# A change to a kernel

A Trainium2 kernel in Tile. Each change is traced through the code before it is run; then its result is given, and at the end why.

## The inputs

From the reference program:

~~~python
D_MODEL = 1024
BATCH = 1
SEQ = 1024
DEPTH = 1
HEAD_DIM = 64
ROPE_THETA = 10000.0
EPS = 1e-6
ATTN_SCALE = HEAD_DIM ** -0.5
Q_BLOCK = 128
DSA_HEADS = 8
DSA_Q_RANK = 256
DSA_KV_RANK = 128
IDX_HEADS = 8
IDX_DIM = 64
IDX_SCALE = IDX_HEADS ** -0.5 * IDX_DIM ** -0.5
DSA_TOPK_MAX = 256
NSA_HEADS = 8
NSA_KV_HEADS = 2
NSA_GROUP = NSA_HEADS // NSA_KV_HEADS
CMP_BLOCK = 32
CMP_STRIDE = 16
SLC_BLOCK = 64
SLC_COUNT = 16
WINDOW = 512
FORCE_BONUS = 1e4
MIX_WIDTH = DSA_HEADS * HEAD_DIM + NSA_HEADS * HEAD_DIM
IN_SIZES = (DSA_Q_RANK, DSA_KV_RANK, IDX_DIM, IDX_HEADS,
            NSA_HEADS * HEAD_DIM, 3 * 2 * NSA_KV_HEADS * HEAD_DIM, NSA_HEADS * 3)
IN_WIDTH = sum(IN_SIZES)
MEM_LEN = 256
XATTN_HEADS = 4
XATTN_HEAD_DIM = 128
D_FF = 4 * D_MODEL
kernel_name = "hybrid_dsa_nsa_memory_block"
~~~

The reference program's inputs, by name, type and shape:

~~~text
x: float32 [1, 1024, 1024]
mem: float32 [1, 256, 1024]
norm1_g: float32 [1, 1024]
w_in: float32 [1, 1024, 1760]
dsa_cq_g: float32 [1, 256]
dsa_ckv_g: float32 [1, 128]
w_dsa_uq: float32 [1, 256, 512]
w_dsa_ukv: float32 [1, 128, 128]
w_idx_q: float32 [1, 256, 512]
idx_k_ln_g: float32 [1, 64]
idx_k_ln_b: float32 [1, 64]
dsa_qn_g: float32 [1, 64]
dsa_kn_g: float32 [1, 64]
nsa_cmp_pe: float32 [1, 2, 32, 64]
w_nsa_cmp: float32 [1, 2, 32, 64, 64]
nsa_qn_g: float32 [1, 64]
nsa_kn_g: float32 [1, 3, 64]
w_out: float32 [1, 1024, 1024]
norm2_g: float32 [1, 1024]
mem_norm_g: float32 [1, 1024]
w_xq: float32 [1, 1024, 512]
w_xk: float32 [1, 1024, 512]
w_xv: float32 [1, 1024, 512]
xq_norm_g: float32 [1, 128]
xk_norm_g: float32 [1, 128]
w_xo: float32 [1, 512, 1024]
norm3_g: float32 [1, 1024]
w_ff_in: float32 [1, 1024, 4096]
w_ff_out: float32 [1, 4096, 1024]
~~~

## The kernel

This version passes the check below. Parts that the changes do not touch are left out, as marked.

~~~python
import math
from contextlib import ExitStack, contextmanager
import numpy as np
import concourse.bass as bass
import concourse.tile as tile
from concourse import mybir
F32 = mybir.dt.float32
F32R = mybir.dt.float32r
BF16 = mybir.dt.bfloat16
U32 = mybir.dt.uint32
I32 = mybir.dt.int32
I16 = mybir.dt.int16
U16 = mybir.dt.uint16
AF = mybir.ActivationFunctionType
ALU = mybir.AluOpType
AX = mybir.AxisListType
PSUM = bass.MemoryType.PSUM
DRAM = bass.MemoryType.DRAM
P = 128
L = 1024
DM = 1024
NT = L // P
PARTS = ((0, 4), (4, 4))
EPS = 1e-6
BIG = 1e30
TOPK = 256
IDX_SCALE = 8 ** -0.5 * 64 ** -0.5
XSCALE = 128 ** -0.5
NCMP = 63
KG = 2
NS = 4
G = 3
RINGS = {
# ... lines 34 to 41 left out
PSUMS = {"p1": {"D": 4, "M": 3, "C": 1}, "main": {"S": 2, "PT": 2, "PV": 1, "D": 2, "M": 1}}
TAGS = {"p1": ("D", "M", "C"), "p2": ("D", "M", "D"), "dn": ("D", "M"), "d2": ("S", "PT"), "d3": ("D", "M")}
PLAN_HEAD = ("ag", "av")
PLAN_MAIN = ("ag",)
PLAN_TAIL = ("ag", "av")
SLC, WIN, DSA, IDX = 0, 2, 4, 5
_INS = ["x", "mem", "norm1_g", "w_in", "dsa_cq_g", "dsa_ckv_g", "w_dsa_uq", "w_dsa_ukv", "w_idx_q", "idx_k_ln_g",
# ... lines 49 to 74 left out
TC_ARGS = {"schedule_with_timeline_sim": True}
PACES = (1.5, 1.35, 1.35, 1.75, 1.75)
REST = 70.0
def drain(gen):
    for _ in gen:
        pass
# ... lines 81 to 94 left out
def until_first(ga, ta, gb, tb):
    da = db = 0.0
    while True:
        if da * tb <= db * ta:
            w = next(ga, None)
            if w is None:
                return
            da += w
        else:
            db += next(gb, None) or tb
        yield
def together(att, fill, projected):
# ... lines 107 to 109 left out
    while la:
        held = part > len(projected)
# ... lines 112 to 121 left out
        else:
# ... lines 123 to 127 left out
            elif la:
                tile_ = x[0]
                da += x[1]
def chain(*gens):
    for x in gens:
        yield from x
def alternate(*streams):
    streams = list(streams)
    i = 0
    while streams:
        i %= len(streams)
        w = next(streams[i], None)
        if w is None:
            streams.pop(i)
        else:
            i += 1
            yield w
def take(gen, amount):
    done = 0.0
    while done < amount:
        w = next(gen, None)
        if w is None:
            return
        done += w
        yield w
def build(nc, tc, I, C, out):
    v, s, g, te = nc.vector, nc.scalar, nc.gpsimd, nc.tensor
    ctx = ExitStack()
    W = {n: I[n][0] for n in I}
    cst = ctx.enter_context(tc.tile_pool(name="cst", bufs=1))
    dr = ctx.enter_context(tc.tile_pool(name="dr", bufs=1, space=DRAM))
    psum = {"pool": None, "n": None}
    at_pool = tc.tile_pool(name="at", bufs=1, side="right", reuse_waits="tile")
    at = at_pool.__enter__()
    sp_pool = tc.tile_pool(name="sp", bufs=1, side="right", reuse_waits="tile")
    srow = sp_pool.__enter__()
    pre_pool = tc.tile_pool(name="pre", bufs=1, reuse_waits="tile")
    pre = pre_pool.__enter__()
    p1_pool, p1_psum = tc.tile_pool(name="p1", bufs=1, reuse_waits="tile"), tc.tile_pool(name="ps1", bufs=1, space=PSUM)
    p1 = p1_pool.__enter__()
    psum.update(pool=p1_psum.__enter__(), n=PSUMS["p1"])
    def pst(tag, shape):
        return psum["pool"].tile(shape, F32, tag=tag, name="ps" + tag, bufs=psum["n"][tag],
                                 padded_shape=[P, 512 // int(np.prod(shape[2:]))] + list(shape[2:]))
    def ring(pool, tag, shape, dt=F32):
        n = RINGS[pool.name if isinstance(pool.name, str) else "dn"][tag]
        return pool.tile(shape, dt, tag=tag, name=tag, bufs=n)
    def row(ap):
        return ap[None, :]
    def const(name, shape, pool=cst):
        t = pool.tile(shape, F32, tag=name, name=name)
        nc.sync.dma_start(t, C[name])
        return t
    def const16(name, shape):
        t = at.tile(shape, BF16, tag=name, name=name)
        f = ring(p1, "x4", shape)
        nc.sync.dma_start(f, C[name])
        v.tensor_copy(t, f)
        return t
    def bcast(name, src, w):
        t = cst.tile([P, w], F32, tag=name, name=name)
        nc.sync.dma_start(t, src.to_broadcast([P, w]))
        return t
    def swap(x):
        return halves(x)[..., ::-1, :]
    def halves(x):
        if len(x.shape) == 2:
            return x.rearrange("p (j i) -> p j i", j=2)
        return x.rearrange("p h (j i) -> p h j i", j=2)
    def mm(o, a, b, start, stop):
        te.matmul(o, a, b, start=start, stop=stop)
    def small(pool, tag, w, dt=F32, bufs=2, p=P):
        return pool.tile([p, w], dt, tag=tag, name=tag, bufs=bufs)
    late = {"x": ring(p1, "x4", [P, DM])}
    nc.sync.dma_start(late["x"], I["x"][0, 0:P, :])
    ident = const("c_ident", [P, P])
    mhalf = cst.tile([P, 1], F32, tag="mhalf", name="mhalf")
    v.memset(mhalf, -0.5)
    def rsqrt_of(pool, ss, n, w, tag):
        ms = small(pool, tag + "ms", w)
        v.tensor_scalar(ms, ss, 1.0 / n, EPS, op0=ALU.mult, op1=ALU.add)
        r = small(pool, tag + "r", w)
        g.tensor_tensor(r, ms, mhalf[:, 0:1].to_broadcast([P, w]), op=ALU.pow)
        return r
    def split_ps(src, hi, lo):
        late["round"] = s.activation(hi, src, AF.Copy).ins
        late["split"] = v.tensor_tensor(lo, src, hi, op=ALU.subtract).ins
    plan = {"i": 0, "w": PLAN_MAIN}
    def split_w(raw, hi, lo, by=None):
        h, l = by or plan["w"][plan["i"] % len(plan["w"])]
        plan["i"] += 0 if by else 1
        if h == "a":
            s.activation(hi, raw, AF.Copy)
        elif h == "v":
            v.tensor_copy(hi, raw)
        else:
            g.tensor_scalar(hi, raw, 1.0, 1.0, op0=ALU.mult, op1=ALU.mult)
        (v if l == "v" else g).tensor_tensor(lo, raw, hi, op=ALU.subtract)
    def load_w(pool, shape, *srcs):
        raw = ring(pool, "wraw", shape)
        for dst, src in srcs:
            nc.sync.dma_start(dst(raw), src)
        hi, lo = ring(pool, "whi", shape, F32R), ring(pool, "wlo", shape, F32R)
        split_w(raw, hi, lo)
        return hi, lo
    made, behind = {}, []
    def keep_behind(n):
        while len(behind) > n:
            for dst, src in behind.pop(0):
                nc.sync.dma_start(dst, src.bitcast(F32))
    def keep_split(key, ws):
        kept = [dr.tile(list(w.shape), F32, tag=f"W{a}{key[0]}_{key[1]}", name=f"W{a}{key[0]}_{key[1]}") for a, w in enumerate(ws)]
        made[key] = kept
        behind.append(list(zip(kept, ws)))
        keep_behind(4)
    ORDER = {4: (0, 1), 0: (2, 0), 1: (1, 2), 5: (0, 1), 6: (2, 0), 2: (1, 2), 3: (1, 2)}
    def load_split(pool, chunk, h):
        where = ORDER[chunk][h]
        got = []
        for k in (2 * h, 2 * h + 1):
            srcs = made[chunk, k]
            if where == 0:
                both = pre.tile([P, 2, KG, 256], F32R, tag="w", name="w", bufs=2)
                ws = [both[:, a] for a in range(2)]
            else:
                ws = [ring(pool, ("whi", "wlo")[where - 1], list(src.shape), F32R) for src in srcs]
            for w, src in zip(ws, srcs):
                nc.sync.dma_start(w.bitcast(F32), src)
            got += [[w[:, i, :] for w in ws] for i in range(KG)]
        return got
    wholes = {"i": 0}
    def load_whole(pool, shape, *srcs):
        wholes["i"] += 1
        raw = ring(pool, ("whi", "wlo")[wholes["i"] % 2], shape)
        for dst, src in srcs:
            nc.sync.dma_start(dst(raw), src)
        return [raw]
    turns = {"i": 0}
    banks = {}
    def bank(pool, shape):
        turns["i"] += 1
        tags = banks[pool.name]
        return pst(tags[turns["i"] % len(tags)], shape)
    def to_T(pool, x_t, xs, nk, tags=None):
        for c in range(0, nk, 4):
            m = min(4, nk - c)
            turns["i"] += 1
            tag = tags[turns["i"] % len(tags)] if tags else TAGS[pool.name][1]
            pt = pst(tag, [P, m, P])
            for j in range(m):
                te.transpose(pt[:, j, :], x_t[:, (c + j) * P:(c + j + 1) * P], ident)
            if len(xs) == 2:
                split_ps(pt, xs[0][:, c:c + m, :], xs[1][:, c:c + m, :])
            elif c % 8 == 0:
                s.activation(xs[0][:, c:c + m, :], pt, AF.Copy)
            else:
                v.tensor_copy(xs[0][:, c:c + m, :], pt)
    def norm_T(pool, x_t, gb, xs):
        ss = small(at, "nss", 1)
        xn = ring(pool, "x4", [P, DM])
        s.activation(xn, x_t, AF.Square, accum_out=ss)
        r = rsqrt_of(at, ss, DM, 1, "n")
        v.scalar_tensor_tensor(xn, x_t, r[:, 0:1], gb, op0=ALU.mult, op1=ALU.mult)
        to_T(pool, xn, xs, DM // P)
    def norm_T2(pool, x_t, gb, xs, tags=None):
        ss = small(pool, "nss", 1)
        s.activation(xs[0], x_t.rearrange("p (k c) -> p k c", c=P), AF.Square, accum_out=ss)
        r = rsqrt_of(pool, ss, DM, 1, "n")
        for c in range(0, DM, 512):
            xn = ring(pool, "relu", [P, 512])
            v.scalar_tensor_tensor(xn, x_t[:, c:c + 512], r[:, 0:1], gb[c // 512], op0=ALU.mult, op1=ALU.mult)
            to_T(pool, xn, [x[:, c // P:c // P + 4] for x in xs], 4, tags)
    def weights(pool, xs, nk, wsrc, parts, chunk=None):
        w = sum(n for _, n in parts)
        if chunk is not None and (chunk, 0) in made:
            for h in range(nk // KG // 2):
                yield from load_split(pool, chunk, h)
            return
        for k0 in range(0, nk, KG):
            kn = min(KG, nk - k0)
            srcs, o = [], 0
            for c0, n in parts:
                srcs.append((lambda r, o=o, n=n: r[:, :, o:o + n],
                             wsrc[k0 * P:(k0 + kn) * P, c0:c0 + n].rearrange("(k p) n -> p k n", p=P)))
                o += n
            ws = load_w(pool, [P, kn, w], *srcs) if len(xs) == 2 else load_whole(pool, [P, kn, w], *srcs)
            if chunk is not None:
                keep_split((chunk, k0 // KG), ws)
            for k in range(kn):
                yield [x[:, k, :] for x in ws]
    def gemm(pool, xs, nk, nt, wsrc, chunks, consume, begun=None, keep=None):
        for ci, parts in enumerate(chunks):
            w = sum(n for _, n in parts)
            gr = begun[ci] if begun and ci < len(begun) else list(
                weights(pool, xs, nk, wsrc, parts, None if keep is None else keep + ci))
            for t in range(nt):
                pt = pst(TAGS[pool.name][0], [P, w])
                for k in range(nk):
                    if len(xs) == 1:
                        mm(pt, xs[0](t, k), gr[k][0], k == 0, k == nk - 1)
                        continue
                    wh, wl = gr[k]
                    xh, xl = xs[0](t, k), xs[1](t, k)
                    mm(pt, xh, wh, k == 0, False)
                    mm(pt, xh, wl, False, False)
                    mm(pt, xl, wh, False, k == nk - 1)
                consume(ci, t, pt)
                yield nk * (5 - len(xs)) * w / 2400.0
    def row_by_row(pool, xs, nk, nt, wsrc, chunks, consume):
        gs = [list(weights(pool, xs, nk, wsrc, parts)) for parts in chunks]
        for t in range(nt):
            for ci, (parts, gr) in enumerate(zip(chunks, gs)):
                yield from gemm(pool, [lambda _, k, x=x, t=t: x(t, k) for x in xs], nk, 1, wsrc, [parts],
                                lambda c, u, pt, ci=ci, t=t: consume(ci, t, pt), [gr])
    def xT(pool, nt, whole=False):
        parts = [pool.tile([P, DM // P, nt * P], F32 if whole else F32R, tag="x" + n, name="x" + n)
                 for n in ("h" if whole else "hl")]
        return (parts, [lambda t, k, x=x: x[:, k, t * P:(t + 1) * P] for x in parts],
                lambda t: [x[:, :, t * P:(t + 1) * P] for x in parts])
    def gain(pool, src, tag="x4"):
        gb = ring(pool, tag, [P, DM])
        nc.sync.dma_start(gb, row(src).to_broadcast([P, DM]))
        return gb
    def gain2(pool, src):
        gs = [ring(pool, "h", [P, 512]) for _ in range(2)]
        for i, gb in enumerate(gs):
            nc.sync.dma_start(gb, row(src[i * 512:(i + 1) * 512]).to_broadcast([P, 512]))
        return gs
    qraw = [[[dr.tile([P, n, 256], F32, tag=f"q{k}{t}{c}", name=f"q{k}{t}{c}") for c in range(2)] for t, n in PARTS]
            for k in range(3)]
    oT_dr = [[dr.tile([P, 4, P], F32, tag=f"o{t}{c}", name=f"o{t}{c}") for c in range(2)] for t in range(NT)]
    KX = [[dr.tile([P, 2, 256], F32R, tag=f"KX{a}{c}", name=f"KX{a}{c}") for c in range(2)] for a in range(2)]
    VX = [[dr.tile([P, 2, 256], F32R, tag=f"VX{a}{c}", name=f"VX{a}{c}") for c in range(2)] for a in range(2)]
    x2_dr = [dr.tile([P, DM], F32, tag=f"x2{t}", name=f"x2{t}") for t in range(NT)]
    ahead = {0: late["x"]}
    def load_x(x_t, t):
        return nc.sync.dma_start(x_t, I["x"][0, t * P:(t + 1) * P, :])
    def norm_ahead(pool):
        gb = gain(pool, W["norm1_g"])
        for t in range(4, 8):
            ss = small(at, "nss", 1)
            s.activation(ring(pool, "x4", [P, DM]), ahead[t], AF.Square, accum_out=ss)
            r = rsqrt_of(at, ss, DM, 1, "n")
            v.scalar_tensor_tensor(ahead[t], ahead[t], r[:, 0:1], gb, op0=ALU.mult, op1=ALU.mult)
            yield 1.0
    def constants(pool):
        pc, kg = [pool.tile([P, 512], F32, tag="pc", name="pc", bufs=2) for _ in range(2)]
        ctab, kg = pc[:, 384:512].rearrange("p (a d) -> p a d", d=64), kg.rearrange("p (a d) -> p a d", d=64)
        nc.sync.dma_start(pc[:, 0:256], row(W["dsa_cq_g"]).to_broadcast([P, 256]))
        nc.sync.dma_start(pc[:, 256:384], row(W["dsa_ckv_g"]).to_broadcast([P, 128]))
        nc.sync.dma_start(ctab[:, 0, :], C["c_ccos"])
        nc.sync.dma_start(ctab[:, 1, :], C["c_csin"])
        v.tensor_tensor(ctab[:, 0, :], ctab[:, 0, :], qg[:, 2, :], op=ALU.mult)
        v.tensor_tensor(ctab[:, 1, :], ctab[:, 1, :], qgs[:, 2, :], op=ALU.mult)
        for h, src in enumerate([W["nsa_kn_g"][1:2], W["nsa_kn_g"][1:2], W["nsa_kn_g"][2:3], W["nsa_kn_g"][2:3],
                                 row(W["dsa_kn_g"]), row(W["idx_k_ln_g"]), row(W["idx_k_ln_b"])]):
            nc.sync.dma_start(kg[:, h, :], src.to_broadcast([P, 64]))
        return pc, kg
    def project(pool, part, late, st):
        t0, nt = PARTS[part]
        whole = part > 0
        _, xf, xt_of = xT(pool, nt)
        begun = []
        if not whole:
            gb1 = ring(pool, "x4", [P, DM])
            s.dma_start(gb1, row(W["norm1_g"]).to_broadcast([P, DM]))
            ws = weights(pool, xf, DM // P, W["w_in"], [(968, 256)], 4)
            for t in range(1, nt):
                begun += [next(ws) for _ in range(KG)]
                ahead[t] = small(srow, "S", L, bufs=NS)
                load_x(ahead[t], t)
            begun += list(ws)
        for t in range(nt):
            if not whole:
                norm_T(pool, ahead.pop(t), gb1, xt_of(t))
                yield 1.0
        pe = late["pe"]
        cq = []
        ckv = [ring(pool, "c4", [P, nt, P], F32 if whole else F32R) for _ in xf[part:]]
        kraw = [ring(pool, "kraw", [P, 6, 64]) for t in range(nt)]
        KT = []
        pc, kg = late["small"] if whole else constants(pool)
        cqg, ckvg, ctab = pc[:, 0:256], pc[:, 256:384], pc[:, 384:512].rearrange("p (a d) -> p a d", d=64)
        lnb = kg[:, 6, :]
        qst = []
        def stage_q(k, c, t, pt):
            if t == 0:
                qst[:] = [ring(pool, "x4" if whole else "st", [P, nt, 256])]
            if k != 1 and t % 2 == part:
                v.tensor_copy(qst[0][:, t, :], pt)
            else:
                s.activation(qst[0][:, t, :], pt, AF.Copy)
            if t == nt - 1:
                nc.sync.dma_start(qraw[k][part][c], qst[0])
        def consume(ci, t, pt):
            T = t0 + t
            if ci in (0, 1):
                w = 256 if ci == 0 else 128
                gn = cqg if ci == 0 else ckvg
                ss = small(pool, "css", 1)
                raw = ring(pool, "relu", [P, 2, 256])
                s.activation(raw[:, 1, :w], pt[:, :w], AF.Square, accum_out=ss)
                s.activation(raw[:, 0, :w], pt[:, :w], AF.Copy)
                r = rsqrt_of(pool, ss, w, 1, "c")
                v.scalar_tensor_tensor(raw[:, 1, :w], raw[:, 0, :w], r[:, 0:1], gn, op0=ALU.mult, op1=ALU.mult)
                dst = [c[:, t, :, :] for c in cq] if ci == 0 else [c[:, t:t + 1, :] for c in ckv]
                to_T(pool, raw[:, 1, :], dst, w // P)
            if ci == 1:
                mu = small(pool, "mu", 1)
                v.tensor_reduce(mu, pt[:, 128:192], axis=AX.X, op=ALU.add)
                v.tensor_scalar(mu, mu, -1.0 / 64, None, op0=ALU.mult)
                v.tensor_scalar(kraw[t][:, IDX, :], pt[:, 128:192], mu[:, 0:1], None, op0=ALU.add)
                v.tensor_scalar(st["wi"][:, T, :], pt[:, 192:200], IDX_SCALE, None, op0=ALU.mult)
                s.activation(st["gi"][:, T, :], pt[:, 200:224], AF.Exp, scale=-1.0)
                v.tensor_scalar(st["gi"][:, T, :], st["gi"][:, T, :], 1.0, None, op0=ALU.add)
                v.reciprocal(st["gi"][:, T, :], st["gi"][:, T, :])
            if ci in (2, 3):
                stage_q(1, ci - 2, t, pt)
            if ci == 4:
                kd = ring(pool, "relu", [P, 4, 2, 64])
                s.activation(kd, pt.rearrange("p (a d) -> p a d", d=64)[:, :, None, :].to_broadcast([P, 4, 2, 64]), AF.Copy)
                p2 = pst("M", [P, 4, P])
                for a in range(4):
                    te.transpose(p2[:, a, :], kd[:, a, :, :].rearrange("p b d -> p (b d)"), ident)
                for kv in range(2):
                    src = p2[:, kv * 2:kv * 2 + 2, :]
                    s.activation(KT[kv][0:64, :, t * P:(t + 1) * P], src[0:64], AF.Copy)
                    v.tensor_copy(KT[kv][64:128, :, t * P:(t + 1) * P - 1], src[64:128, :, 1:])
            if ci in (5, 6):
                b = ci - 5
                V = st["V"][b]
                s.activation(kraw[t][:, 2 * b:2 * b + 2, :], pt[:, :128].rearrange("p (a d) -> p a d", d=64), AF.Copy)
                split_ps(pt[:, 128:256].rearrange("p (a d) -> p a d", d=64), V[:, T, :, 0, :], V[:, T, :, 1, :])
        def w_in(chunks, first, begun=None):
            return gemm(pool, xf, DM // P, nt, W["w_in"], chunks,
                        lambda ci, t, pt: consume(ci + first, t, pt), begun and [begun], first)
        def consume_kv(ci, t, pt):
            s.activation(kraw[t][:, DSA, :], pt[:, :64], AF.Copy)
            split_ps(pt[:, 64:128], st["Vd"][:, t0 + t, 0, :], st["Vd"][:, t0 + t, 1, :])
        def k_prep():
            for t in range(nt):
                T = t0 + t
                kr = kraw[t]
                ta = ring(pool, "relu", [P, 6, 64])
                s.activation(ta, kr, AF.Square)
                ss = small(pool, "kss", 6)
                v.tensor_reduce(ss, ta, axis=AX.X, op=ALU.add)
                r = rsqrt_of(pool, ss, 64, 6, "k")
                v.tensor_tensor(kr, kr, r[:, :, None].to_broadcast([P, 6, 64]), op=ALU.mult)
                g.tensor_tensor(kr, kr, kg[:, 0:6, :], op=ALU.mult)
                g.tensor_tensor(kr[:, IDX, :], kr[:, IDX, :], lnb, op=ALU.add)
                tb = ring(pool, "relu", [P, 6, 64])
                g.tensor_tensor(halves(ta), halves(kr), cos[:, T, None, None, :].to_broadcast([P, 6, 2, 32]), op=ALU.mult)
                v.tensor_tensor(halves(tb), swap(kr), halves(sin[:, T, :])[:, None, :, :].to_broadcast([P, 6, 2, 32]),
                                op=ALU.mult)
                kd = ring(pool, "x4", [P, 6, 2, 64])
                v.tensor_tensor(kd, ta[:, :, None, :].to_broadcast([P, 6, 2, 64]),
                                tb[:, :, None, :].to_broadcast([P, 6, 2, 64]), op=ALU.add)
                for h0, hn in ((0, 4), (4, 2)):
                    p2 = pst("M", [P, hn, P])
                    for h in range(hn):
                        te.transpose(p2[:, h, :], kd[:, h0 + h, :, :].rearrange("p b d -> p (b d)"), ident)
                    dst = st["K"][:, h0:h0 + hn, T * P:(T + 1) * P]
                    s.activation(dst, p2, AF.Copy)
                    v.tensor_tensor(dst[64:128], p2[64:128], dst[64:128], op=ALU.subtract)
                for u in range(4 if part + t == 0 else 0):
                    ahead[4 + u] = small(srow, "S", L, bufs=NS)
                    tc.keep_in_program_order(load_x(ahead[4 + u], 4 + u))
                yield 1.0
        KT += [ring(pool, "c8", [P, 2, nt * P + (0 if part else 16)]) for _ in range(2)]
        cq += [ring(pool, "c8", [P, nt, 2, P], F32 if whole else F32R) for _ in xf[part:]]
        for kv in range(0 if part else 2):
            p3 = pe[:, kv, :].rearrange("p (a l) -> p a l", a=2)
            g.tensor_copy(KT[kv][0:64, :, nt * P:], p3[0:64])
            g.tensor_copy(KT[kv][64:128, :, nt * P:nt * P + 15], p3[64:128, :, 1:])
        if whole:
            begun = late["first"] + load_split(pool, 4, 1)
        first = w_in([[(968, 256)]], 4, begun)
        for t in range(nt if whole else 0):
            to_T(pool, ahead.pop(t0 + t), xt_of(t), DM // P, ("M", "D"))
            yield 1.0
            if t > 0:
                yield next(first)
        yield from first
        yield from w_in([[(0, 256)], [(256, 200), (1736, 24)]], 0)
        pair_ = (w_in([[(1224, 256)], [(1480, 256)]], 5), compress(pool, part, KT, pe, st, ctab))
        yield from (alternate if part == 0 else chain)(*pair_)
        yield from gemm(pool, [lambda t, k, c=c: c[:, t, :] for c in ckv], 1, nt,
                        W["w_dsa_ukv"], [[(0, 128)]], consume_kv)
        if not whole:
            late["first"] = load_split(None, 4, 0)
            late["small"] = constants(pre)
        rows = memory_rows() if whole else None
        yield from alternate(w_in([[(456, 256)], [(712, 256)]], 2), k_prep())
        if not whole:
            late["q"] = pre.tile([P, 4, 64], F32, tag="q", name="q")
            nc.sync.dma_start(late["q"], qraw[1][0][0][:, 0, :].rearrange("p (h d) -> p h d", d=64))
            keep_behind(0)
        mem = memory(pool, rows) if whole else None
        if whole:
            next(mem)
        ups = chain(*[gemm(pool, [lambda t, k, c=c: c[:, t, k, :] for c in cq], 2, nt,
                           W[name], [[(0, 256)], [(256, 256)]],
                           lambda ci, t, pt, k=k: stage_q(k, ci, t, pt)) for k, name in ((0, "w_dsa_uq"), (2, "w_idx_q"))])
        yield from alternate(ups, take(mem, 4.0) if whole else norm_ahead(pool))
        if whole:
            yield from mem
    def compress(pool, part, KT, pe, st, ctab):
        t0, nt = PARTS[part]
        m0, nm = t0 * 8, nt * 8
        wc = W["w_nsa_cmp"].rearrange("k l d e -> k d l e")
        for kv in range(2):
            n = nm + (1 if part == 0 else 0)
            cp = pst(TAGS[pool.name][2], [P, 2, n])
            raw = ring(pool, "x4", [P, 8, 2, 64])
            for j in range(2):
                for odd in range(2):
                    nc.sync.dma_start(raw[odd * 64:odd * 64 + 64, :, j, :], wc[kv][:, j * 16 + odd:j * 16 + 16:2, :])
            for r in range(8):
                mm(cp, raw[:, r].rearrange("p j e -> p (j e)"), KT[kv][:, :, 2 * r::16], r == 0, r == 7)
            yield 1.0
            cb = st["cb"][kv]
            if part == 0:
                b1 = small(pool, "cb1", 1, p=64)
                s.activation(b1, cp[64:128, 1, nm:n], AF.Copy)
                v.tensor_tensor(cb, cp[0:64, 0, nm:n], b1, op=ALU.add)
            cT = st["cT"][kv]
            s.activation(cT[:, :, m0:m0 + nm], cp[0:64, :, 0:nm], AF.Identity, bias=cb[:, 0:1])
            c1 = ring(pool, "relu", [P, 2, nm])[0:64]
            s.activation(c1, cp[64:128, :, 0:nm], AF.Copy)
            skip = 1 if part == 0 else 0
            dst = cT[:, :, m0 + skip - 1:m0 + nm - 1]
            v.tensor_tensor(dst, dst, c1[:, :, skip:], op=ALU.add)
            p2 = pst("M", [P, P])
            if kv == 0:
                te.transpose(p2[:, 0:64], cT.rearrange("p a n -> p (a n)"), ident[0:64, 0:64])
                ta = ring(pool, "relu", [P, 6, 64])
                ss = small(pool, "kcss", 1)
                s.activation(ta[:, 0, :], p2[:, 0:64], AF.Copy)
                s.activation(ta[:, 1, :], p2[:, 0:64], AF.Square, accum_out=ss)
                r = rsqrt_of(pool, ss, 64, 1, "kc")
                v.tensor_tensor(ta[:, 1, :], ta[:, 0, :], ctab[:, 0, :], op=ALU.mult)
                v.tensor_tensor(halves(ta[:, 2, :]), swap(ta[:, 0, :]), halves(ctab[:, 1, :]), op=ALU.mult)
                v.tensor_tensor(ta[:, 1, :], ta[:, 1, :], ta[:, 2, :], op=ALU.add)
                kcd = ta[:, 4:6, :]
                v.tensor_scalar(kcd, ta[:, 1:2, :].to_broadcast([P, 2, 64]), r[:, 0:1], None, op0=ALU.mult)
                p3 = pst("M", [P, 2, 64])
                te.transpose(p3.rearrange("p a n -> p (a n)"), kcd.rearrange("p a n -> p (a n)"), ident)
                Kc = st["Kc"][part] = at.tile([P, 2, 64], F32R, tag="Kc", name="Kc", bufs=len(PARTS))
                s.activation(Kc, p3, AF.Copy)
                v.tensor_tensor(Kc[64:128], p3[64:128], Kc[64:128], op=ALU.subtract)
            else:
                Vc = st["Vc"][part] = at.tile([P, 2, 2, 64], F32R, tag="Vc", name="Vc", bufs=len(PARTS))
                c2 = ring(pool, "relu", [P, 2, 2, 64])[0:64]
                v.tensor_copy(c2, cT[:, :, None, :].to_broadcast([64, 2, 2, 64]))
                for gg in range(2):
                    te.transpose(p2[:, gg * 64:(gg + 1) * 64], c2[:, gg, :, :].rearrange("p b n -> p (b n)"), ident[0:64, 0:64])
                split_ps(p2.rearrange("p (a d) -> p a d", a=2), Vc[:, :, 0, :], Vc[:, :, 1, :])
            yield 1.0
    def part_of(t):
        return max(i for i, (a, _) in enumerate(PARTS) if a <= t)
    def q_prep(aw, t, kind, hg):
        part = part_of(t)
# ... lines 591 to 597 left out
        if kind == 2:
            A, B = cos[:, t, None, None, :].to_broadcast([P, 4, 2, 32]), sin[:, t, :]
        else:
# ... lines 601 to 603 left out
            A, B = halves(tab[:, 0, :])[:, None, :, :].to_broadcast([P, 4, 2, 32]), tab[:, 1, :]
# ... lines 605 to 616 left out
        qh = aw.tile([P, 4, P], F32R, tag=own[0], name=own[0], bufs=own[2])
        ql = aw.tile([P, 4, P], F32R, tag=own[1], name=own[1], bufs=own[2])
        p2 = pst("PT", [P, 4, P])
# ... lines 620 to 623 left out
    def chunks_of(n):
        if n <= 4:
            return [(0, n)]
        a = (n + 1) // 2
        return [(0, a), (a, n - a)]
# ... lines 629 to 688 left out
    def scores(aw, qh, ql, K, kt0, nk, mask, gate):
        sums = small(aw, "sums", 2)
        Ss = []
        for hh in range(2):
            S = small(srow, "S", L, bufs=NS)[:, :nk * P]
# ... lines 694 to 714 left out
    def values(aw, pv, Ss, V, kt0, nk, first, last):
        for c in range(0, nk, 2):
# ... lines 717 to 721 left out
            ph = aw.tile([P, 2, 2, P], F32R, tag="ph", name="ph", bufs=2)[:, :n]
            pl = aw.tile([P, 2, 2, P], F32R, tag="pl", name="pl", bufs=2)[:, :n]
# ... lines 724 to 729 left out
    def finish(aw, t, c, pv):
        oc = small(aw, "oc", 256)[0:64].rearrange("p (h q) -> p h q", h=2)
        s.activation(oc, pv[64:128], AF.Copy)
        v.tensor_tensor(oc, pv[0:64], oc, op=ALU.add)
        nc.sync.dma_start(oT_dr[t][c // 4][:, c % 4, :].rearrange("(h d) q -> d h q", h=2), oc)
    def pair(qh, ql, p):
        i = 2 * p
        return [qh[:, i + a, :] for a in range(2)], [ql[:, i + a, :] for a in range(2)]
    def causal_mask(t):
        return lambda c, n: causal[:, 512 - n * P:] if c + n == t + 1 else None
    def gate_of(st, t, h0, n, br):
        return st["gi"][:, t, :].rearrange("p (h b) -> p h b", b=3)[:, h0:h0 + n, br]
    def nsa(aw, st, t):
        kt0 = max(0, t - 4)
        def win_mask(c, n):
            if kt0 + c + n == t + 1:
                return causal[:, 512 - n * P:]
            return window[:, :n * P] if c == 0 and t >= 4 else None
        def cmp_scores(q, hg, p):
            a = pair(*q, p)
            sp = pst("S", [P, 2, 64])
            S = small(aw, "cS", P, bufs=1).rearrange("p (h n) -> p h n", h=2)
# ... lines 752 to 769 left out
        def cmp_values(pv, hg, S):
            p2 = pst("PT", [P, 2, P])
            for h in range(2):
                te.transpose(p2[:, h, :], S[:, h].rearrange("p b n -> p (b n)"), ident)
            ph = aw.tile([P, 2, 2, P], F32R, tag="ph", name="cph", bufs=2)[:, 0]
            s.activation(ph, p2, AF.Copy)
            v.tensor_tensor(ph[64:128], p2[64:128], ph[64:128], op=ALU.subtract)
            mm(pv, st["Vc"][part_of(t)][:, hg, :, :].rearrange("p l d -> p (l d)"), ph, True, False)
        for hg in range(2):
            units = []
            for p in range(2):
                acc = []
                def start(S, acc=acc, hg=hg):
                    acc.append(pst("PV", [P, 2, P]))
                    cmp_values(acc[0], hg, S)
                units.append((0.3, lambda q, hg=hg, p=p: cmp_scores(q, hg, p), 0.9, start))
                for b, (kt, mk) in enumerate(((0, causal_mask(t)), (kt0, win_mask))):
                    nk = t + 1 - kt
                    def sc(q, b=b, kt=kt, mk=mk, nk=nk, hg=hg, p=p):
                        return scores(aw, *pair(*q, p), lambda c, e: st["K"][:, 2 * b + hg, c * P:e * P], kt, nk, mk,
                                      gate_of(st, t, hg * 4 + 2 * p, 2, b + 1))
                    def va(Ss, b=b, kt=kt, nk=nk, hg=hg, p=p, acc=acc):
                        values(aw, acc[0], Ss, lambda k: st["V"][b][:, k, hg, :, :].rearrange("p l d -> p (l d)"),
                               kt, nk, False, b == 1)
                        if b == 1:
                            finish(aw, t, 4 + hg * 2 + p, acc[0])
# ... lines 796 to 801 left out
                def sc(q, p=p):
                    mk = causal_mask(t)
                    if t >= 2:
                        mk = lambda c, n: st["dm"][t][:, c * P:(c + n) * P]
                    return scores(aw, *pair(*q, p), lambda c, e: st["K"][:, DSA, c * P:e * P], 0, t + 1, mk, None)
                def va(Ss, hg=hg, p=p):
                    pv = pst("PV", [P, 2, P])
                    values(aw, pv, Ss, lambda k: st["Vd"][:, k, :, :].rearrange("p l d -> p (l d)"), 0, t + 1, True, True)
                    finish(aw, t, hg * 2 + p, pv)
# ... lines 811 to 815 left out
        late = None
        for i, (t, (_, units)) in enumerate(groups):
# ... lines 818 to 832 left out
    def tile_work(t):
        return 4 * (1.2 + 0.7 * (t + 1) + 0.7 * min(t + 1, 5)) + 4 * 0.7 * (t + 1) + 2.8
    def attend(aw, st):
        main = attention(aw, st)
        held = []
        def of_tile(t):
            while True:
                x = held.pop() if held else next(main, None)
                if x is None:
                    return
                if x[0] > t:
                    held.append(x)
                    return
                yield x[1]
# ... lines 847 to 855 left out
    def memory_rows():
        rows = [pre.tile([P, 2, KG, 256], F32, tag="w", name="w", bufs=2).rearrange("p a k n -> p (a k n)") for t in range(2)]
        for t in range(2):
            nc.sync.dma_start(rows[t], I["mem"][0, t * P:(t + 1) * P, :])
        return rows
    def memory(pool, rows):
        gbm, xns = [pool.tile([P, DM // P, 4 * P], F32, tag="x" + n, name="x" + n).rearrange("p (t k) n -> p t (k n)", k=2)
# ... lines 863 to 865 left out
        xkg = pool.tile([P, P], F32, tag="xkg", name="xkg")
        nc.sync.dma_start(xkg, row(W["xk_norm_g"]).to_broadcast([P, P]))
        mT = [ring(pool, "c8", [P, 4, 2 * P]) for _ in range(2)]
        xf = [lambda t, k: mT[k // 4][:, k % 4, t * P:(t + 1) * P]]
        begun = list(weights(pool, xf, DM // P, W["w_xk"], [(0, 256)]))
        yield 0.0
        for t in range(2):
            ss = small(pool, "nss", 1)
            xn = xns[:, t]
            s.activation(xn, rows[t], AF.Square, accum_out=ss)
            r = rsqrt_of(pool, ss, DM, 1, "n")
            yield 1.0
            v.scalar_tensor_tensor(xn, rows[t], r[:, 0:1], gbm, op0=ALU.mult, op1=ALU.mult)
            for c in range(2):
                to_T(pool, xn[:, c * 512:(c + 1) * 512], [mT[c][:, :, t * P:(t + 1) * P]], 4)
            yield 1.0
        def consume_v(ci, t, pt):
            hl = ring(pool, "relu", [P, 2, 256], F32R)
            split_ps(pt, hl[:, 0, :], hl[:, 1, :])
            for a in range(2):
                g.dma_start(VX[a][ci][:, t, :], hl[:, a, :])
        def consume_k(ci, t, pt):
# ... lines 888 to 898 left out
            for a in range(2):
                g.dma_start(KX[a][ci][:, :, t * P:(t + 1) * P], hl[:, a])
        for name, consume in (("w_xk", consume_k), ("w_xv", consume_v)):
            yield from gemm(pool, xf, DM // P, 2, W[name], [[(0, 256)], [(256, 256)]], consume,
                            [begun] if name == "w_xk" else None)
    def residual_add(x2):
        def add_to(ci, t, pt):
            w = pt.shape[-1]
            dst = x2[t][:, ci * w:(ci + 1) * w]
            v.tensor_tensor(dst, pt, dst, op=ALU.add)
        return add_to
    def norm_of(*a):
        norm_T2(*a)
        yield 1.0
    def between(pool, t0, nt, x2s, keep, res=None, then=None, room=None, pace=None):
        parted, four = res is not None, [[(c * 256, 256)] for c in range(4)]
        if parted:
            o_of = [[ring(pool, "b4", [P, 8, P], F32R) for a in range(2)] for t in range(nt)]
            rows = [lambda t, k, a=a: o_of[t][a][:, k, :] for a in range(2)]
            first = [list(weights(pool, rows, 8, W["w_out"], four[0]))]
            for t in range(nt):
                for c in (1, 0):
                    raw = ring(pool, "wraw", [P, 4, P])
                    nc.sync.dma_start(raw, oT_dr[t0 + t][c])
                    split_w(raw, *[o[:, c * 4:c * 4 + 4, :] for o in o_of[t]])
        else:
            if room:
                o_of = [room[0][:, t] for t in range(nt)]
                first = [[[room[1][:, c, k, :]] for k in range(8)] for c in range(2)]
                for c in range(2):
                    for k in range(0, 8, KG):
                        nc.sync.dma_start(room[1][:, c, k:k + KG, :], W["w_out"][k * P:(k + KG) * P, c * 256:(c + 1) * 256]
                                          .rearrange("(k p) n -> p k n", p=P))
            else:
                o_of = [ring(pool, "b4", [P, 8, P]) for t in range(nt)]
            rows = [lambda t, k: o_of[t][:, k, :]]
            if not room:
                first = [list(weights(pool, rows, 8, W["w_out"], four[0]))]
            for t in range(0 if pace else nt):
                for c in (1, 0):
                    nc.sync.dma_start(o_of[t][:, c * 4:c * 4 + 4, :], oT_dr[t0 + t][c])
        x2 = [ring(res or pool, "b4", [P, DM]) for t in range(nt)]
        for t in range(nt):
            nc.sync.dma_start(x2[t], I["x"][0, (t0 + t) * P:(t0 + t + 1) * P, :])
        add_to = residual_add(x2)
        gb2 = None
        for t in range(nt if pace else 0):
            if t > 0:
                yield t0 + t, pace
            for c in (1, 0):
                nc.sync.dma_start(o_of[t][:, c * 4:c * 4 + 4, :], oT_dr[t0 + t][c])
            one = gemm(pool, [lambda _, k, t=t: o_of[t][:, k, :]], 8, 1, W["w_out"], four,
                       lambda ci, _, pt, t=t: add_to(ci, t, pt), None if t else first)
            if t == 0:
                yield from one
                _, xf, xt_of = xT(pool, nt, True)
                gb2 = gain2(pool, W["norm2_g"])
                before = norm_of(pool, x2[0], gb2, xt_of(0))
            else:
                yield from alternate(one, before)
                before = norm_of(pool, x2[t], gb2, xt_of(t))
        if pace:
            yield from before
        else:
            yield from gemm(pool, rows, 8, nt, W["w_out"], four, add_to, first)
        if pace:
            pass
        elif room:
            xf, xt_of = [lambda t, k: room[2][:, k, t * P:(t + 1) * P]], lambda t: [room[2][:, :, t * P:(t + 1) * P]]
        elif parted:
            xs = [[ring(pool, "b4", [P, 8, P], F32R) for a in range(2)] for t in range(nt)]
            xf, xt_of = [lambda t, k, a=a: xs[t][a][:, k, :] for a in range(2)], lambda t: xs[t]
        else:
            _, xf, xt_of = xT(pool, nt, True)
        gb2 = gb2 or gain2(pool, W["norm2_g"])
        for t in range(0 if pace else nt):
            yield from norm_of(pool, x2[t], gb2, xt_of(t))
        kx, pts, items, prs = {}, {}, [], {}
        if parted:
# ... lines 978 to 995 left out
        def stored(src, ci):
            hl = [ring(pool, "h", [P, 2, 256], F32R) for _ in range(2)]
            for a in range(2):
                g.dma_start(hl[a], src[a][ci])
            return hl
# ... lines 1001 to 1033 left out
        def memory_values(ci, us):
# ... lines 1035 to 1037 left out
            for h in range(2):
                p2 = pst(TAGS[pool.name][1], [P, 2, n])
                for k in range(2):
                    for i, t in enumerate(us):
                        te.transpose(p2[:, k, i * P:(i + 1) * P], prs[ci, t][:, h, k * P:(k + 1) * P], ident)
                ph, pl = ring(pool, "h", [P, 2, n], F32R), ring(pool, "h", [P, 2, n], F32R)
                split_ps(p2, ph, pl)
                split.append((ph, pl))
            pv = pst(TAGS[pool.name][0], [P, 2, n])
            for h, (ph, pl) in enumerate(split):
                hs = slice(h * P, (h + 1) * P)
                for k in range(2):
# ... lines 1050 to 1058 left out
        if not keep and "res" in late:
            kept = [ring(late["res"], "b4", [P, DM]) for t in range(nt)]
            x2s.update((t0 + t, kept[t]) for t in range(nt))
            def add_to(ci, t, pt):
                cs = slice(ci * 256, (ci + 1) * 256)
                v.tensor_tensor(kept[t][:, cs], pt, x2[t][:, cs], op=ALU.add)
# ... lines 1065 to 1084 left out
        xs = xt_of(1)
# ... lines 1086 to 1103 left out
        add_to = residual_add(x2)
        (xh, xl), _, xt_of = made["x"]
# ... lines 1106 to 1153 left out
    def mlp_tail(pool, res, x2s, t0, gb3, before_rest, open_wide):
        x2 = {}
        (xh, xl), _, xt_of = xT(pool, 4)
        def start(t):
            if t0 + t in x2s:
                x2[t] = x2s[t0 + t]
            else:
                x2[t] = ring(res, "b4", [P, DM])
                nc.sync.dma_start(x2[t], x2_dr[t0 + t])
            norm_T2(pool, x2[t], gb3, xt_of(t), ("M", "PT") if t > 1 else None)
# ... lines 1164 to 1184 left out
        def down(pt, hs, ws, us):
            for f, ((hh, hl), (wh, wl)) in enumerate(zip(hs, ws)):
                mm(pt, hh[:, us], wh, f == 0, False)
                mm(pt, hh[:, us], wl, False, False)
                mm(pt, hl[:, us], wh, False, f == len(hs) - 1)
# ... lines 1190 to 1219 left out
        def seven(wide, f4, sums, fresh, behind_norms):
# ... lines 1221 to 1227 left out
            T = {"B11": 0, "B21": 1, "T1": 2, "B22": 3, "T2": 4, "T3": 5, "T4": 6, "B12": 7}
            def operand(b):
                ws = []
                for raw in raws:
                    hi, lo = ring(pool, "whi", [P, 512], F32R), ring(pool, "wlo", [P, 512], F32R)
                    with behind_norms(fresh):
                        split_w(raw[:, T[b], :], hi, lo, "av")
                    ws.append((hi, lo))
                return ws
            hs, rs = [], []
            def split_h(x, names):
                n = len(names)
                hh, hl = [ring(wide, "h" + z, [P, 2, 256], F32R) for z in "hl"]
                g.tensor_scalar(hh[:, 0:n, :], x[:, 0:n, :], 1.0, 1.0, op0=ALU.mult, op1=ALU.mult)
                g.tensor_tensor(hl[:, 0:n, :], x[:, 0:n, :], hh[:, 0:n, :], op=ALU.subtract)
                hs[-1].update({nm: (hh[:, u, :], hl[:, u, :]) for u, nm in enumerate(names)})
# ... lines 1244 to 1280 left out
        def combine(sums):
            def add(dst, src):
                v.tensor_tensor(dst, src, dst, op=ALU.add)
            for j in range(2):
                c11, c12, c21, c22 = [x2[t + j][:, c * 512:(c + 1) * 512] for t in (0, 2) for c in range(2)]
                p1_, p5, p6, p7 = [sums[x][j] for x in ("P1", "P5", "P6", "P7")]
                for dst, src in ((c11, p1_), (p6, p1_), (p5, p6), (c12, p5), (c21, p6), (c21, p7), (c22, p5), (c22, p7)):
                    add(dst, src)
                    yield 0.7
# ... lines 1290 to 1301 left out
        def behind_norms(fresh):
            with ExitStack() as both:
                for ins in normed if fresh else ():
                    both.enter_context(tc.issue_after(ins))
                yield
        sums = {x: [wide.tile([P, 512], F32, tag=f"{x}{j}", name=f"{x}{j}") for j in range(2)] for x in ("P1", "P5", "P6", "P7")}
# ... lines 1308 to 1314 left out
    def pe_stack():
        pe = p1.tile([P, 2, 32], F32, tag="pe", name="pe")
        pe2 = ring(p1, "relu", [P, 2, 2, 64])
        for j in range(2):
            nc.sync.dma_start(pe2[0:32, :, j, :], W["nsa_cmp_pe"].rearrange("k l d -> l k d"))
        pp = pst("M", [P, 2, 32])
        for kv in range(2):
            te.transpose(pp[:, kv, :], pe2[0:32, kv, :, :].rearrange("p a d -> p (a d)"), ident[0:32, 0:32])
        s.activation(pe, pp, AF.Copy)
        return pe
    st = {
        "K": at.tile([P, 6, L], F32R, tag="K", name="K"),
        "V": [at.tile([P, NT, 2, 2, 64], F32R, tag=f"V{b}", name=f"V{b}") for b in range(2)],
        "Vd": at.tile([P, NT, 2, 64], F32R, tag="Vd", name="Vd"),
        "Kc": {},
        "Vc": {},
        "cT": [at.tile([64, 2, 64], F32, tag=f"cT{kv}", name=f"cT{kv}") for kv in range(2)],
        "cb": [at.tile([64, 1], F32, tag=f"cb{kv}", name=f"cb{kv}") for kv in range(2)],
        "wi": at.tile([P, NT, 8], F32, tag="wi", name="wi"),
        "gi": at.tile([P, NT, 24], F32, tag="gi", name="gi"),
# ... lines 1335 to 1341 left out
    for _ in range(PARTS[0][1]):
# ... lines 1343 to 1345 left out
    qg = at.tile([P, 3, 64], F32, tag="qg", name="qg")
# ... lines 1347 to 1350 left out
    qgs = at.tile([P, 3, 64], F32, tag="qgs", name="qgs")
# ... lines 1352 to 1361 left out
    psum.update(pool=ctx.enter_context(tc.tile_pool(name="ps", bufs=1, reuse_waits="tile", space=PSUM)), n=PSUMS["main"])
    aw_pool = tc.tile_pool(name="aw", bufs=1, side="right", reuse_waits="tile")
    dn_pool = tc.tile_pool(name="dn", bufs=1, reuse_waits="tile")
    aw = aw_pool.__enter__()
    projected = []
    late["x2s"] = {}
    def fill():
        for part in range(1, len(PARTS)):
            with tc.tile_pool(name="p2", bufs=1, reuse_waits="tile") as p2:
# ... lines 1371 to 1382 left out
        rows = dn.tile([P, 2, 8 * 256], F32, tag="xh", name="xh")
        room = [rows[:, 0, :].rearrange("p (t k n) -> p t k n", t=2, k=8),
                dn.tile([P, 2, 8, 256], F32, tag="xl", name="xl"), rows[:, 1, :].rearrange("p (k n) -> p k n", k=8)]
# ... lines 1386 to 1391 left out
    res_pool = tc.tile_pool(name="res", bufs=1, side="right", reuse_waits="tile")
# ... lines 1393 to 1396 left out
    d2_pool = tc.tile_pool(name="d2", bufs=1, side="right", reuse_waits="tile")
# ... lines 1398 to 1404 left out
    d3_pool = tc.tile_pool(name="d3", bufs=1, reuse_waits="tile")
    d3 = d3_pool.__enter__()
    d4_pool = tc.tile_pool(name="d4", bufs=1, side="right", reuse_waits="tile")
    def open_wide():
        d2_pool.__exit__(None, None, None)
        return d4_pool.__enter__()
# ... lines 1411 to 1415 left out
def kernel(**inputs):
# ... lines 1417 to 1419 left out
    arrays, I, C = {}, {}, {}
    for name in _INS:
        a = np.ascontiguousarray(inputs[name])
        arrays[f"in_{name}_dram"] = a
        I[name] = nc.dram_tensor(f"in_{name}_dram", a.shape, mybir.dt.from_np(a.dtype), kind="ExternalInput").ap()
    for name, a in shape_constants().items():
        a = np.ascontiguousarray(a)
        arrays[f"in_{name}_dram"] = a
        C[name] = nc.dram_tensor(f"in_{name}_dram", a.shape, mybir.dt.from_np(a.dtype), kind="ExternalInput").ap()
    out = nc.dram_tensor("out_0_dram", (1, L, DM), F32, kind="ExternalOutput").ap()
# ... lines 1430 to 1434 left out
~~~

## The check

Each version is built for the chip and then run in the instruction-level simulator with its race detector on. The run must end, and the outputs must be finite and agree with the reference within bounds. A version can fail by a data race, a semaphore race, a deadlock, NaN or inf, wrong values, a read of memory that it has not written, or a refusal by the build. The simulator fills memory that was never written with NaN and refuses most reads of bytes that still belong to an earlier tile. Tile gives a tile its slot at its first write; tiles of one tag take their slots in the order in which the code first writes them, while other ready work may be reordered; a deadlock over slots is found when the kernel is built.

## Change 1, to the kernel above

~~~diff
--- before.py
+++ after.py
@@ -297,13 +297,14 @@
             xn = ring(pool, "relu", [P, 512])
             v.scalar_tensor_tensor(xn, x_t[:, c:c + 512], r[:, 0:1], gb[c // 512], op0=ALU.mult, op1=ALU.mult)
             to_T(pool, xn, [x[:, c // P:c // P + 4] for x in xs], 4, tags)
-    def weights(pool, xs, nk, wsrc, parts, chunk=None):
+    LAST_FIRST = (4, 5, 6, 7, 0, 1, 2, 3)
+    def weights(pool, xs, nk, wsrc, parts, chunk=None, ks=None):
         w = sum(n for _, n in parts)
         if chunk is not None and (chunk, 0) in made:
             for h in range(nk // KG // 2):
                 yield from load_split(pool, chunk, h)
             return
-        for k0 in range(0, nk, KG):
+        for k0 in (ks or range(nk))[::KG]:
             kn = min(KG, nk - k0)
             srcs, o = [], 0
             for c0, n in parts:
@@ -315,22 +316,22 @@
                 keep_split((chunk, k0 // KG), ws)
             for k in range(kn):
                 yield [x[:, k, :] for x in ws]
-    def gemm(pool, xs, nk, nt, wsrc, chunks, consume, begun=None, keep=None):
+    def gemm(pool, xs, nk, nt, wsrc, chunks, consume, begun=None, keep=None, ks=None):
         for ci, parts in enumerate(chunks):
             w = sum(n for _, n in parts)
             gr = begun[ci] if begun and ci < len(begun) else list(
-                weights(pool, xs, nk, wsrc, parts, None if keep is None else keep + ci))
+                weights(pool, xs, nk, wsrc, parts, None if keep is None else keep + ci, ks))
             for t in range(nt):
                 pt = pst(TAGS[pool.name][0], [P, w])
-                for k in range(nk):
+                for i, k in enumerate(ks or range(nk)):
                     if len(xs) == 1:
-                        mm(pt, xs[0](t, k), gr[k][0], k == 0, k == nk - 1)
+                        mm(pt, xs[0](t, k), gr[i][0], i == 0, i == nk - 1)
                         continue
-                    wh, wl = gr[k]
+                    wh, wl = gr[i]
                     xh, xl = xs[0](t, k), xs[1](t, k)
-                    mm(pt, xh, wh, k == 0, False)
+                    mm(pt, xh, wh, i == 0, False)
                     mm(pt, xh, wl, False, False)
-                    mm(pt, xl, wh, False, k == nk - 1)
+                    mm(pt, xl, wh, False, i == nk - 1)
                 consume(ci, t, pt)
                 yield nk * (5 - len(xs)) * w / 2400.0
     def row_by_row(pool, xs, nk, nt, wsrc, chunks, consume):
@@ -387,7 +388,7 @@
         t0, nt = PARTS[part]
         whole = part > 0
         _, xf, xt_of = xT(pool, nt)
-        begun = []
+        begun = late["first"] + load_split(pool, 4, 1) if whole else []
         if not whole:
             gb1 = ring(pool, "x4", [P, DM])
             s.dma_start(gb1, row(W["norm1_g"]).to_broadcast([P, DM]))
@@ -500,8 +501,6 @@
             p3 = pe[:, kv, :].rearrange("p (a l) -> p a l", a=2)
             g.tensor_copy(KT[kv][0:64, :, nt * P:], p3[0:64])
             g.tensor_copy(KT[kv][64:128, :, nt * P:nt * P + 15], p3[64:128, :, 1:])
-        if whole:
-            begun = late["first"] + load_split(pool, 4, 1)
         first = w_in([[(968, 256)]], 4, begun)
         for t in range(nt if whole else 0):
             to_T(pool, ahead.pop(t0 + t), xt_of(t), DM // P, ("M", "D"))
@@ -512,13 +511,18 @@
         yield from w_in([[(0, 256)], [(256, 200), (1736, 24)]], 0)
         pair_ = (w_in([[(1224, 256)], [(1480, 256)]], 5), compress(pool, part, KT, pe, st, ctab))
         yield from (alternate if part == 0 else chain)(*pair_)
-        yield from gemm(pool, [lambda t, k, c=c: c[:, t, :] for c in ckv], 1, nt,
-                        W["w_dsa_ukv"], [[(0, 128)]], consume_kv)
+        if whole:
+            wkv = [[pool.tile([P, P], F32, tag="wkv", name="wkv")]]
+            nc.sync.dma_start(wkv[0][0], W["w_dsa_ukv"][:, 0:P])
+        else:
+            wkv = list(weights(pool, ckv, 1, W["w_dsa_ukv"], [(0, P)]))
+        ukv = gemm(pool, [lambda t, k, c=c: c[:, t, :] for c in ckv], 1, nt,
+                   W["w_dsa_ukv"], [[(0, P)]], consume_kv, [wkv])
         if not whole:
             late["first"] = load_split(None, 4, 0)
             late["small"] = constants(pre)
         rows = memory_rows() if whole else None
-        yield from alternate(w_in([[(456, 256)], [(712, 256)]], 2), k_prep())
+        yield from alternate(w_in([[(456, 256)], [(712, 256)]], 2), chain(ukv, k_prep()))
         if not whole:
             late["q"] = pre.tile([P, 4, 64], F32, tag="q", name="q")
             nc.sync.dma_start(late["q"], qraw[1][0][0][:, 0, :].rearrange("p (h d) -> p h d", d=64))
@@ -915,7 +919,7 @@
         if parted:
             o_of = [[ring(pool, "b4", [P, 8, P], F32R) for a in range(2)] for t in range(nt)]
             rows = [lambda t, k, a=a: o_of[t][a][:, k, :] for a in range(2)]
-            first = [list(weights(pool, rows, 8, W["w_out"], four[0]))]
+            first = [list(weights(pool, rows, 8, W["w_out"], four[0], None, LAST_FIRST))]
             for t in range(nt):
                 for c in (1, 0):
                     raw = ring(pool, "wraw", [P, 4, P])
@@ -924,7 +928,7 @@
         else:
             if room:
                 o_of = [room[0][:, t] for t in range(nt)]
-                first = [[[room[1][:, c, k, :]] for k in range(8)] for c in range(2)]
+                first = [[[room[1][:, c, k, :]] for k in LAST_FIRST] for c in range(2)]
                 for c in range(2):
                     for k in range(0, 8, KG):
                         nc.sync.dma_start(room[1][:, c, k:k + KG, :], W["w_out"][k * P:(k + KG) * P, c * 256:(c + 1) * 256]
@@ -933,7 +937,7 @@
                 o_of = [ring(pool, "b4", [P, 8, P]) for t in range(nt)]
             rows = [lambda t, k: o_of[t][:, k, :]]
             if not room:
-                first = [list(weights(pool, rows, 8, W["w_out"], four[0]))]
+                first = [list(weights(pool, rows, 8, W["w_out"], four[0], None, LAST_FIRST))]
             for t in range(0 if pace else nt):
                 for c in (1, 0):
                     nc.sync.dma_start(o_of[t][:, c * 4:c * 4 + 4, :], oT_dr[t0 + t][c])
@@ -948,7 +952,7 @@
             for c in (1, 0):
                 nc.sync.dma_start(o_of[t][:, c * 4:c * 4 + 4, :], oT_dr[t0 + t][c])
             one = gemm(pool, [lambda _, k, t=t: o_of[t][:, k, :]], 8, 1, W["w_out"], four,
-                       lambda ci, _, pt, t=t: add_to(ci, t, pt), None if t else first)
+                       lambda ci, _, pt, t=t: add_to(ci, t, pt), None if t else first, None, LAST_FIRST)
             if t == 0:
                 yield from one
                 _, xf, xt_of = xT(pool, nt, True)
@@ -960,7 +964,7 @@
         if pace:
             yield from before
         else:
-            yield from gemm(pool, rows, 8, nt, W["w_out"], four, add_to, first)
+            yield from gemm(pool, rows, 8, nt, W["w_out"], four, add_to, first, None, LAST_FIRST)
         if pace:
             pass
         elif room:
~~~

### Trace

**Step 1. Hunks in order.**
- `weights` gains `ks`. Its outer loop becomes `(ks or range(nk))[::KG]`. It touches tags `wraw`, `whi` and `wlo`.
- `gemm` gains `ks`. Weights are indexed by position `i`, operands by `k`, and start/stop follow `i`.
- `project`: `load_split(pool, 4, 1)` for part 1 moves up to the first lines. It touches tag `whi` of p2.
- The old place of that load is removed.
- The `w_dsa_ukv` weights are loaded first: a new p2 tile `wkv` [128,128] F32 in part 1, ring tiles in part 0. The gemm becomes the generator `ukv`, chained before `k_prep` and alternated with chunks 2 and 3. It touches PSUM tag `D`, `c4`, `kraw` and `Vd`.
- `between`: the four ways of running `w_out` take `LAST_FIRST`.

**Step 2. The slice in `weights`.** `LAST_FIRST[::2]` is (4, 6, 0, 2). Each gives `kn = min(2, 8 - k0) = 2`, so the rows are 512..767, 768..1023, 0..255 and 256..511. The yield order is blocks 4,5,6,7,0,1,2,3, the same as `LAST_FIRST`. Without `ks`, `range(8)[::2]` gives 0,2,4,6, and `range(1)[::2]` gives 0 with `kn = 1`. The key `k0 // KG` is used only where `chunk` is given, and the `LAST_FIRST` callers pass `None`. The slice is right.

**Step 3. `gemm` by hand.** Trip i=0 has k=4: operand block 4, `gr[0]` = block 4, start true. Trip i=4 has k=0, `gr[4]` = block 0, start false. Trip i=7 has k=3, `gr[7]` = block 3, stop true. The first matmul alone clears the written bits, as the Trainium skill's PSUM page requires of an accumulation group. With `ks` absent, i equals k. `row_by_row` passes nk weights and no `ks`, so it is unchanged.

**Step 4. Do all `between` callers pair the two orders?**
- Parted: `first` is built with `LAST_FIRST` and its gemm takes `LAST_FIRST`. Later chunks pass `ks` through to `weights`.
- Room: `first` lists `room[1][:, c, k, :]` for k in `LAST_FIRST`. The DMAs still write slice k from row k*128, so `gr[0]` holds block 4. Chunks 2 and 3 go through `weights` with `ks`.
- Paced: t=0 takes `first`; t>0 passes `None` and loads with `ks`.

The positional arguments land on `begun`, `keep=None`, `ks`. Every path pairs. All of `o_of[t]` is written by the DMAs for c in (1, 0) or by the splits, so k=4..7 reads written bytes.

**Step 5. The moved `load_split`.** The expression parses as `(late["first"] + load_split(...)) if whole else []`, so part 0 never reads `late["first"]`. `ORDER[4][1]` is 1, which asks four `whi` tiles of p2. Between the new and old positions stand `c4`, `kraw`, `c8` and copies, none of tag `whi`, so that tag's order is unchanged. The DRAM sources `made[4, 2]` and `made[4, 3]` were written in part 0, with `keep_behind(0)` flushing the rest. This closes.

**Step 6. Part 1's `wkv`.** `xf[part:]` has one member, so `ckv` has one F32 tile. `begun=[wkv]` gives `gr = [[tile]]`, and `gr[0][0]` is the [128,128] tile. The DMA reads `W["w_dsa_ukv"][:, 0:P]`, 128 rows by 128 columns, fully writing it. Both operands are F32 in SBUF and the output is [128,128] in PSUM: legal. The growth is 512 B per partition in p2; its total cannot be formed from the printed lines.

**Step 7. Parity of `wholes`.** One `load_whole` fewer shifts later loads between `whi` and `wlo`. `w_xk` still takes two of each as `begun`, while the `ups` chunks take one tile at a time. Chunks 2 and 3 use four of each tag through `load_split`, so each ring must serve four live tiles. Two held plus one cycling fits either parity.

**Step 8. Part 0's weights.** `ckv` has two members, so `weights(pool, ckv, 1, ...)` goes through `load_w` and yields `[hi, lo]`. `gr[0]` unpacks as `wh, wl`. Only `len(xs)` is used of `ckv` there. Shapes hold.

**Step 9. Do those ring tiles now block chunk 2?** The order is w_in t0, ukv t0, w_in t1, ukv t1, w_in t2, ukv t2, w_in t3, ukv t3. Before w_in t0, four `whi` and four `wlo` tiles of chunk 2 are asked for while the ukv pair is still live. If p1's rings held exactly four, the fourth tile would wait for ukv t3. That matmul's `D` tile comes after w_in t0..t3, which could fill all four `D` slots with unfinished sums: a cycle. With five or more slots per tag no wait of that kind exists. The p1 counts in `RINGS` are left out. `keep_behind(4)` issues the copy of tile n only after tile n+4 is split, which suggests a deeper ring but does not prove one. In part 1, where chunk 2 takes four of each by `load_split`, the separate `wkv` tile avoids this cycle. The question remains open for part 0 only.

**Step 10. Order of `kraw`.** `consume_kv` writes `kraw[t][:, DSA, :]`, and `k_prep` reads all six entries. `chain(ukv, k_prep())` exhausts all four ukv rows first, so code order is write then read, and Tile orders the engines. The other entries come from chunks 1, 5 and 6, finished before. `Vd` is still written within `project`.

**Step 11. Lifetimes and neighbours.** `ckv` lives longer, but the printed lines ask no other `c4` tile inside that span. `constants(pre)` and `load_split(None, 4, 0)` now precede ukv's matmuls and share no tile with them. `late["first"]` reads `made[4, 0]` and `made[4, 1]`, whose copies were issued when later chunks pushed them out of `behind`. In `k_prep`, the `S` slots for `ahead[4..7]` follow the consumed `ahead[1..3]`. In part 1, `memory_rows` takes both `w` slots after chunk 6, and chunks 2 and 3 use only places 1 and 2. Part 1's two `D` slots are each drained by their own consumer, with ukv's weight outside the rings.

**Step 12. Weighing.** Arithmetic, indexing, shapes and write-before-read all close. The riskiest change is part 0's ukv weight pair held in `whi`/`wlo` across chunk 2's loads, which would deadlock at build with exactly four slots; no printed line fixes that count. The 512 B of `wkv` is a minor space risk. The riskiest new read, `kraw` in `k_prep`, is closed by `chain(ukv, k_prep())`. The forecast is a pass, with deadlock as the main alternative.

Verdict before the run: it passes the check (chance of passing: 76 in 100).

### Result

The version passed the check. It also gave the right result on a Trainium2 chip.

## Why change 1 passed

A near version deadlocked:

~~~text
DeadlockException: Deadlock detected!
Tile xh_4871 (needed by I-4873, InstDMACopy from kernel.py::864) is waiting for a slot of tag 'xh' (without tag= or offset=, a tile's tag is its name) of pool 'p2' (bufs=1); all of that tag's slots are held by xh_1948.
Tile whi_4365 (needed by I-4367, InstDMACopy from kernel.py::255) is waiting for a slot of tag 'whi' (without tag= or offset=, a tile's tag is its name) of pool 'p2' (bufs=4); all of that tag's slots are held by whi_4019, whi_4020, whi_4023, whi_4024.
[cut]
~~~

From that version to this one:

~~~diff
--- before.py
+++ after.py
@@ -512,6 +512,11 @@
         pair_ = (w_in([[(1224, 256)], [(1480, 256)]], 5), compress(pool, part, KT, pe, st, ctab))
         yield from (alternate if part == 0 else chain)(*pair_)
+        if whole:
+            wkv = [[pool.tile([P, P], F32, tag="wkv", name="wkv")]]
+            nc.sync.dma_start(wkv[0][0], W["w_dsa_ukv"][:, 0:P])
+        else:
+            wkv = list(weights(pool, ckv, 1, W["w_dsa_ukv"], [(0, P)]))
         ukv = gemm(pool, [lambda t, k, c=c: c[:, t, :] for c in ckv], 1, nt,
-                   W["w_dsa_ukv"], [[(0, 128)]], consume_kv)
+                   W["w_dsa_ukv"], [[(0, P)]], consume_kv, [wkv])
         if not whole:
             late["first"] = load_split(None, 4, 0)
~~~

The easiest place to break was the `ukv` weight in part 1. In the near version `gemm` had no `begun`, so it asked for that weight at its first `next`, after `w_in` had loaded chunk 2. With one operand `load_whole` runs. Part 0 has two operands everywhere, so this is its first call: `wholes["i"]` becomes 1 and picks `wlo`. `ORDER[2] = (1, 2)` had just put four tiles in `whi` and four in `wlo`.

The message gives p2 `bufs=4` for `whi`, all held. The waiting `InstDMACopy` is, by its counted line, the copy in `load_split`, most likely chunk 3's, queued behind chunk 2. The wait on `wlo` is likely in the cut part; that p2's `wlo` also has four slots is inferred, since its count is not printed. Chunk 2 lets go only after row 3. But rows alternate, and row 1's `D` tile follows `ukv` row 0's in code order. By the stated rule on first writes, it waits for the missing weight: a cycle. The wait for `xh` is likely downstream.

Here `wkv[0][0]` is its own p2 tile, loaded before the alternation and passed as `[wkv]`. It needs no ring slot, so `ukv` row 0 can run. Part 0 takes its pair through `weights` before chunk 2. The rule comes from the check's text; the tags come from the code.

The trace in hindsight. The forecast was right. Step 9 decided it: "the separate `wkv` tile avoids this cycle" is the protection whose absence deadlocked the near version. Recounted: slice 4, 6, 0, 2; four `whi` tiles for `ORDER[4][1]`; `wkv` 128 × 4 = 512 B; two `D` slots in part 1. Step 7's inference that the rings serve four tiles agrees with p2's `bufs=4` for `whi`. Step 9's doubt on part 0 rested on the left-out p1 counts in `RINGS`; the successful build settles that no such deadlock arises there, without giving the count. It also settles the space doubt of steps 6 and 12. Step 12 ranked part 0 riskiest, while the near message names pool `p2`.

To carry over. When a GEMM is turned into a generator and alternated with another that fills the same weight rings, check where its weights are first asked for, and whether the slots it needs are freed only by rows whose PSUM tiles come after its own in code order.
